# A change to a kernel

A Trainium2 kernel in raw Bass. Each change is traced through the code before it is run; then its result is given, and at the end why.

## The inputs

From the reference program:

~~~python
D_MODEL = 2048
BATCH = 1
SEQ = 256
DEPTH = 4
N_MIXERS = 4
N_SSD = (DEPTH + 3) // 4
N_FOX = (DEPTH + 2) // 4
N_MLA = (DEPTH + 1) // 4
N_S5 = DEPTH // 4
ALPHA = (2.0 * DEPTH) ** 0.25
BETA = (8.0 * DEPTH) ** -0.25
LN_EPS = 1e-5
RMS_EPS = 1e-6
Q_BLOCK = 128
SSD_EXPAND = 2
SSD_D_INNER = SSD_EXPAND * D_MODEL
SSD_HEADDIM = 64
SSD_HEADS = SSD_D_INNER // SSD_HEADDIM
SSD_GROUPS = 8
SSD_STATE = 128
SSD_CONV = 4
SSD_CHUNK = 128
SSD_CONV_DIM = SSD_D_INNER + 2 * SSD_GROUPS * SSD_STATE
SSD_IN_DIM = SSD_D_INNER + SSD_CONV_DIM + SSD_HEADS
DT_PROJ_SCALE = 0.1
FOX_HEADS = 16
FOX_HEAD_DIM = D_MODEL // FOX_HEADS
FOX_WIDTH = FOX_HEADS * FOX_HEAD_DIM
FOX_IN_DIM = 4 * FOX_WIDTH + FOX_HEADS
FGATE_PROJ_SCALE = 0.1
MLA_HEADS = 16
MLA_Q_RANK = 512
MLA_KV_RANK = 512
MLA_NOPE = 128
MLA_ROPE = 64
MLA_V = 128
MLA_WIDTH = MLA_HEADS * MLA_V
MLA_IN_DIM = MLA_Q_RANK + MLA_KV_RANK + MLA_ROPE + MLA_WIDTH
ROPE_BASE = 10000.0
S5_WIDTH = D_MODEL
S5_GROUP = 16
def setup_inputs(seed=0):
    out = dict(first_inputs(seed))
    for name, value in second_inputs(seed + 1).items():
        if name != "x":
            out[name + "_2"] = value
    return out
def setup_inputs(seed=0):
    import zlib
    import numpy as np
    out = dict(_drawn_inputs(seed))
    spreads = {}
    factors = {'ssd_conv_b': 5.59,
     'ssd_norm_w': 8.0,
     'mla_q_norm': 8.0,
     'mla_kv_norm': 8.0,
     's5_lambda_re': 64.0,
     's5_lambda_im': 64.0,
     's5_log_step': 64.0,
     's5_b_re': 64.0,
     's5_b_im': 64.0,
     's5_c_re': 64.0,
     's5_c_im': 64.0,
     's5_d': 6.666,
     's5_w_glu': 2.892,
     's5_b_glu': 8.0,
     'g_mix_2': 3.149,
     'diff_lambda_2': 4.531,
     'diff_subln_2': 5.566,
     'g_cross_2': 8.0,
     'g_mem_2': 8.0,
     'g_ffn_2': 4.094,
     'conv_b_2': 28.654,
     'g_final_2': 7.703}
    for name, (base, spread) in spreads.items():
        noise = np.random.default_rng([zlib.crc32(name.encode()), seed]).standard_normal(out[name].shape)
        drawn = base * np.exp(spread * noise) if base else spread * noise
        out[name] = jnp.asarray(drawn.astype(out[name].dtype))
    for name, factor in factors.items():
        out[name] = (out[name] * factor).astype(out[name].dtype)
    return out
~~~

## The kernel

This version passes the check below. Parts that the changes do not touch are left out, as marked.

~~~python
from contextlib import ExitStack
import numpy as np
import concourse.bass as bass
from concourse import mybir
F32 = mybir.dt.float32
F32R = mybir.dt.float32r
I32 = mybir.dt.int32
ACT = mybir.ActivationFunctionType
ALU = mybir.AluOpType
AX = mybir.AxisListType
P = 128
T = 256
TT = T // P
D = 2048
KC = D // P
N = 512
SLOT = 4 * N
RAWS = 2
PARTS = 4
LEAD = 3
# ... lines 21 to 24 left out
SSD_GROUPS, SSD_HEADS, SSD_INNER = 8, 64, 4096
# ... lines 26 to 29 left out
FOX_SLOT = SSD_GROUPS * 16 + 1
# ... lines 31 to 35 left out
FFN_SLOT = CROSS_SLOT + 8
SLOTS = FFN_SLOT + 11 * 12
def weight_stream(w):
    stream = np.zeros((SLOTS, P, SLOT), np.float32)
# ... lines 40 to 50 left out
    def columns(m, *ranges, rows=D):
        for r in range(0, rows, 4 * P):
            put(*[(m, r, 4, c, n) for c, n in ranges])
    def rows(m, r, k):
        for c in range(0, D, N):
            put((m, r, k, c, N))
    def narrow(m):
# ... lines 58 to 72 stand in the diff
            columns(w["fox_w_in"], *[(i * D + h * P, P) for i in range(4)])
            if h == 0:
                narrow(w["fox_w_in"][:, 4 * D:])
            if b and h == 4 * b + 1:
                rows(w["fox_w_out"], (b - 1) * N, 4)
    rows(w["fox_w_out"], 3 * N, 4)
# ... lines 79 to 120 left out
    for h in range(MIX_HEADS):
        q, step = mix_columns(h)
# ... lines 123 to 150 left out
C_ID, C_TRI, C_TRIQ, C_ONES = 0, 128, 256, 384
# ... lines 152 to 155 left out
C_NHALF = C_FREQ + 32
CONSTS = C_NHALF + 64
# ... lines 158 to 183 left out
def arrays(w):
# ... lines 185 to 188 left out
    con, hot, add = shape_constants()
# ... lines 190 to 221 left out
class At:
    def __init__(self, first, step=0, it=None):
        self.first, self.step, self.it = first, step, it
    def plus(self, k):
        return At(self.first + k, self.step, self.it)
    def half(self):
        assert self.step % 2 == 0
        return At(self.first // 2, self.step // 2, self.it)
    def times(self, k):
        return At(self.first * k, self.step * k, self.it)
    def value(self):
        return self.first if self.it is None else self.it * self.step + self.first
def wait(engine, sem, at, k=0):
    at = at.plus(k) if isinstance(at, At) else At(at + k)
    if at.it is not None:
        assert at.step + at.first > 0
        engine.wait_ge(sem, at.value())
    elif at.first > 0:
        engine.wait_ge(sem, at.first)
class Claims:
    def __init__(self):
        self.used, self.local, self.step, self.it = [0, 0], [0, 0], (0, 0), None
    def loop(self, it, step, start=1):
        self.it, self.step, self.local, self.start = it, step, [0, 0], start
    def end(self, iterations):
        assert self.local == list(self.step), self.local
        self.used = [u + iterations * s for u, s in zip(self.used, self.step)]
        self.loop(None, (0, 0))
    def claim(self, pair):
        if self.it is None:
            self.used[pair] += 1
            return At(self.used[pair] - 1)
        self.local[pair] += 1
        return At(self.used[pair] - self.start * self.step[pair] + self.local[pair] - 1, self.step[pair], self.it)
# ... lines 256 to 258 left out
def program(nc, a, keep):
    def sb(name, shape, dt=F32, within=keep):
        return within.enter_context(nc.sbuf_tensor(name, shape, dt))
    def sem(name):
        return keep.enter_context(nc.semaphore(name))
    acc = sb("acc", [P, TT, D])
    XH = sb("XH", [P, KC, T], F32R)
    XL = sb("XL", [P, KC, T], F32R)
    raw = sb("raw", [P, RAWS, SLOT])
# ... lines 268 to 271 left out
    con = sb("con", [P, CONSTS])
# ... lines 273 to 289 left out
    ident = con[:, C_ID:C_ID + P]
# ... lines 291 to 297 left out
    with ExitStack() as s:
        natbc = sb("natbc", [P, TT, 256], within=s)
        natx = sb("natx", [P, TT, N], within=s)
        natz = sb("natz", [P, TT, N], within=s)
# ... lines 302 to 313 left out
        acsg = sb("acsg", [P, TT, E8], within=s)
        acs = sb("acs", [P, TT, 64], within=s)
# ... lines 316 to 412 left out
    bank = [banks[:, i, :] for i in range(8)]
    pairs = [(bank[0], bank[1]), (bank[2], bank[3])]
    COPIES = 32
    acs_dram = nc.dram_tensor("acs_scratch", [SSD_HEADS, T], F32, kind="Internal").ap()
    cum_dram = nc.dram_tensor("cum_scratch", [FOX_HEADS, T], F32, kind="Internal").ap()
    rvec_dram = nc.dram_tensor("rvec_scratch", [COPIES, MIX_HEADS, N], F32, kind="Internal").ap()
    raw_loaded = [sem(f"raw_loaded{i}") for i in range(RAWS)]
    hi_ready = sem("hi_ready")
    lo_ready = sem("lo_ready")
# ... lines 422 to 427 stand in the diff
    xt_done = sem("xt_done")
    xh_ready = sem("xh_ready")
# ... lines 430 to 446 left out
    dt_ready = sem("dt_ready")
# ... lines 448 to 554 left out
    coT_done = sem("coT_done")
    coh_ready = sem("coh_ready")
# ... lines 557 to 562 stand in the diff
        return 4 * 384 if r < 8 or (r - 8) % 12 < 8 else 2 * N
    EARLY = {x + LEAD for x in (FOX_SLOT, MLA_SLOT, S5_SLOT, MIX_SLOT, CROSS_SLOT, FFN_SLOT)}
    def split_high(act, n, early=False):
        if n.it is None and (n.first >= SLOTS or (n.first in EARLY and not early)):
            return
        wait(act, raw_loaded[n.first % RAWS], n.half().times(16), 16)
        wait(act, slots_used, n, 1 - PARTS)
        at = slice(0, slot_width(n))
        nc.scalar.activation(WH[:, n.first % PARTS, at], raw[:, n.first % RAWS, at], ACT.Copy).then_inc(hi_ready, 1)
    def split_low(dve, n, early=False):
        if n.it is None and (n.first >= SLOTS or (n.first in EARLY and not early)):
            return
        wait(dve, hi_ready, n, 1)
        at = slice(0, slot_width(n))
        nc.vector.tensor_tensor(WL[:, n.first % PARTS, at], raw[:, n.first % RAWS, at],
                                WH[:, n.first % PARTS, at].bitcast(F32), ALU.subtract).then_inc(lo_ready, 1)
    def first_lows(pool, slot, r):
        pool.wait_ge(src_ready, 4 * (r - 1) + 2)
        for n in range(slot, slot + 2):
            pool.wait_ge(hi_ready, n + 1)
            pool.wait_ge(lo_ready, n)
# ... lines 584 to 588 left out
            ins.then_inc(lo_ready, 1)
    def products(pe, n, chunks, width, pair, first, last, xh=XH, xl=XL, k0=0, cols=None, done=True, only=None,
                 tts=range(TT)):
        wait(pe, lo_ready, n, 1)
        place = n.first % PARTS
        wh = WH[:, place, 0:chunks * width].rearrange("p (k n) -> p k n", k=chunks)
        wl = WL[:, place, 0:chunks * width].rearrange("p (k n) -> p k n", k=chunks)
        lo, hi = cols or (0, width)
        for k in only or range(chunks):
            for tt in tts:
                out = pairs[pair][tt][:, lo:hi]
                at = slice(tt * P, tt * P + P)
                start, stop = first and k == 0, last and k == chunks - 1
                nc.tensor.matmul(out, xh[:, k0 + k, at], wh[:, k, lo:hi], start=start, stop=False)
                nc.tensor.matmul(out, xh[:, k0 + k, at], wl[:, k, lo:hi], start=False, stop=False)
                ins = nc.tensor.matmul(out, xl[:, k0 + k, at], wh[:, k, lo:hi], start=False, stop=stop)
        if done:
            ins.then_inc(slots_used, 1)
    def products_across(pe, n, pair, s, ks=range(4)):
        wait(pe, lo_ready, n, 1)
# ... lines 609 to 621 left out
    def out_products_of(pe, claims, n, c, pair, chunks=4, first=0):
        wait(pe, free[pair], claims.claim(pair))
        products(pe, n.plus(c), chunks, N, pair, True, True, YH, YL, k0=first)
    def begin_half(pe, claims, slot, chunks, begun, c, upto):
        if begun[c] == 0 and c % 2 == 0:
            wait(pe, free[c // 2], claims.claim(c // 2))
        half_products(pe, At(slot + c), chunks, bank[c][:, :], 0, range(begun[c], upto))
        begun[c] = upto
    def last_products(pe, claims, slot, i, source, chunks=4, begun=(0, 0, 0, 0)):
        for tt in range(TT):
            for c in range(4):
                if c % 2 == 0 and (tt or not begun[c]):
                    wait(pe, free[c // 2], claims.claim(c // 2))
# ... lines 635 to 640 left out
    def half_products(pe, n, chunks, out, tt, ks):
        wait(pe, lo_ready, n, 1)
# ... lines 643 to 651 left out
    def first_products(pe, claims, n, width, pair, i, source):
        wait(pe, free[pair], claims.claim(pair))
        for s in range(2):
            pe.wait_ge(xl_ready, 8 * i + s + 1)
            products(pe, n.plus(s), 4, width, pair, s == 0, False, k0=4 * s, tts=(0,), done=False)
        turn_groups(pe, i, source, 4, 6)
        for s in range(2):
            pe.wait_ge(xl_ready, 8 * i + 4 + s + 1)
            products(pe, n.plus(s), 4, width, pair, s == 0, False, k0=4 * s, tts=(1,))
            turn_groups(pe, i, source, 6 + s, 7 + s)
        pe.wait_ge(xl_ready, 8 * i + 7)
        products(pe, n.plus(2), 4, width, pair, False, False, k0=8)
        pe.wait_ge(xl_ready, 8 * i + 8)
        products(pe, n.plus(3), 4, width, pair, False, True, k0=12)
    def add_half(dve, slot, tt, c):
# ... lines 667 to 673 left out
        if c % 2:
            ins.then_inc(free[c // 2], 1)
# ... lines 676 to 678 left out
    def add_out(dve, n, c, pair):
        wait(dve, slots_used, n, c + 1)
        for tt in range(TT):
            at = acc[:, tt, c * N:c * N + N]
            ins = nc.vector.tensor_tensor(at, at, pairs[pair][tt][:, :], ALU.add)
        ins.then_inc(free[pair], 1)
    def evacuate(act, dst, pair, n, width=N):
        wait(act, slots_used, n, 1)
        for tt in range(TT):
            ins = nc.scalar.activation(dst[:, tt, 0:width], pairs[pair][tt][:, 0:width], ACT.Copy)
        ins.then_inc(free[pair], 1)
# ... lines 690 to 694 left out
    def narrow_products(pe, n, out):
        wait(pe, lo_ready, n, 1)
        place = n.first % PARTS
        wh = WH[:, place, :].rearrange("p (k n) -> p k n", k=KC)
        wl = WL[:, place, :].rearrange("p (k n) -> p k n", k=KC)
        for k in range(KC):
            nc.tensor.matmul(out, wh[:, k, :], XH[:, k, :], start=k == 0, stop=False)
            nc.tensor.matmul(out, wl[:, k, :], XH[:, k, :], start=False, stop=False)
            ins = nc.tensor.matmul(out, wh[:, k, :], XL[:, k, :], start=False, stop=k == KC - 1)
        ins.then_inc(slots_used, 1)
    def turn_groups(pe, i, source, lo, hi):
        for q in range(lo, hi):
# ... lines 707 to 713 stand in the diff
            for k in range(4):
                ins = nc.tensor.transpose(bank[4 + q % 4][:, k * P:k * P + P],
                                          source[:, tt, (c + k) * P:(c + k + 1) * P], ident)
            ins.then_inc(xt_done, 1)
    def turn_high(act, i, lo=0, hi=8):
        for q in range(lo, hi):
            tt, c = q // 4, 4 * (q % 4)
            if i == 5:
                act.wait_ge(slots_used, CKV_SLOT + 2 * (q % 4) + 2)
            act.wait_ge(xt_done, 8 * i + q + 1)
            nc.scalar.activation(XH[:, c:c + 4, tt * P:tt * P + P],
                                 bank[4 + q % 4][:, :].rearrange("p (k t) -> p k t", k=4), ACT.Copy).then_inc(xh_ready, 1)
    def turn_low(dve, i, lo=0, hi=8):
        for q in range(lo, hi):
            tt, c = q // 4, 4 * (q % 4)
            dve.wait_ge(xh_ready, 8 * i + q + 1)
            at = (slice(None), slice(c, c + 4), slice(tt * P, tt * P + P))
            nc.vector.tensor_tensor(XL[at], bank[4 + q % 4][:, :].rearrange("p (k t) -> p k t", k=4),
                                    XH[at].bitcast(F32), ALU.subtract).then_inc(xl_ready, 1)
    def scale_residual(dve):
        for tt in range(TT):
            nc.vector.tensor_scalar(acc[:, tt, :], acc[:, tt, :], ALPHA, None, ALU.mult)
        dve.drain()
# ... lines 737 to 740 left out
        for tt in range(TT):
            nc.vector.bn_stats(stats[:, tt, c, :], source[:, tt, c * N:c * N + N])
    def last_out(dve, slot, i, norm, begun=False):
# ... lines 744 to 754 left out
        if i is not None:
            turn_low(dve, i, 2, 6)
            dve.wait_ge(lo_ready, slot + 3 + LEAD)
# ... lines 758 to 775 left out
    def aggregate(dve, tt, of=stats):
# ... lines 777 to 795 left out
        def norm(dve, tt, of=stats):
# ... lines 797 to 814 left out
        for tt in range(TT):
# ... lines 816 to 825 left out
    def load_norm(pool, r):
        if r > 1:
            pool.wait_ge(src_ready, 4 * (r - 1))
        pool.dma_start(gain[:, :], a["gains"][r - 1, :].partition_broadcast(P)).then_inc(norm_loaded, 16)
        if r in LAYER_NORMS:
            pool.dma_start(offs[:, :], a["ln_b"][LAYER_NORMS.index(r), :].partition_broadcast(P)).then_inc(norm_loaded, 16)
    def ssd_tensor(pe, claims):
# ... lines 833 to 846 left out
        def diagonal(g, c):
# ... lines 848 to 850 left out
                wait(pe, state_ready, g, 1)
            for e in range(E8):
# ... lines 853 to 881 stand in the diff
                    source = natx[:, tt, k * P:k * P + P] if k < 4 else natbc[:, tt, (k - 4) * P:(k - 3) * P]
                    ins = nc.tensor.transpose(bank[4 + k // 2][:, (k % 2) * T + tt * P:(k % 2) * T + tt * P + P],
# ... lines 884 to 890 stand in the diff
                    nc.tensor.transpose(bank[4 + tt][:, k * P:k * P + P], xc[:, k, tt * P:tt * P + P], ident)
            nc.tensor.transpose(bank[6][:, 0:P], xc[:, 4, 0:P], ident).then_inc(back_done, 1)
            for c in range(TT):
# ... lines 894 to 929 stand in the diff
            act.drain().then_inc(dt_rows, 1)
        def high_out(g):
            wait(act, yt_done, g, 1)
            for k in range(4):
                ins = nc.scalar.activation(YH[:, k, :], bank[6 + k // 2][:, (k % 2) * T:(k % 2) * T + T], ACT.Copy,
                                           scale=nwg(g, k))
            ins.then_inc(yh_ready, 1)
# ... lines 937 to 994 stand in the diff
    def nwg(g, k):
        if g.it is None:
            return nw[:, 4 * g.first + k:4 * g.first + k + 1]
        return nw[:, bass.ds(g.it * 4 + (4 * g.first + k), 1)]
    def ssd_vector(dve):
        dve.wait_ge(params_loaded, 16 * 5)
        nc.vector.tensor_scalar(hrow[:, :], hrow[:, :], 0.5, None, ALU.mult)
        def time_steps(n):
            wait(dve, slots_used, n, 1)
# ... lines 1004 to 1009 stand in the diff
            nc.vector.reciprocal(t4, acsT)
            nc.vector.scalar_tensor_tensor(acsT, acsT, -1.0, t2, ALU.add, ALU.subtract)
            dve.drain()
            nc.vector.tensor_tensor(acsT, acsT, t4, ALU.mult)
            dve.drain()
            nc.vector.tensor_tensor(t3, t3, acsT, ALU.subtract)
            dve.drain()
            nc.vector.scalar_tensor_tensor(t1, t1, 0.0, t3, ALU.max, ALU.add)
            dve.drain()
            nc.vector.tensor_scalar(dtaT, t1, hcol[:, 1:2], -1.0, ALU.mult, ALU.mult)
            nc.vector.tensor_scalar(dtT, t1, 0.5, None, ALU.mult)
            dve.drain()
            for c in range(TT):
                nc.vector.tensor_tensor_scan(acsT[:, c * P:c * P + P], ones[0:64, :], dtaT[:, c * P:c * P + P], 0.0,
                                             ALU.mult, ALU.add)
            dve.drain().then_inc(dt_asked, 1)
        def time_columns():
            dve.wait_ge(dt_turned, 1)
            for i, x in enumerate((dt, acs, ea)):
                ins = nc.vector.tensor_copy(x[:, :, :].rearrange("p t h -> p (t h)"), bank[6][:, i * P:i * P + P])
            ins.then_inc(dt_ready, 1)
            dve.drain()
        def heads(x, g, lo=0, n=E8):
            if g.it is None:
                return x[:, g.first * E8 + lo:g.first * E8 + lo + n]
            return x[:, bass.ds(g.it * E8 + (g.first * E8 + lo), n)]
# ... lines 1036 to 1046 left out
        def seg(g, k):
# ... lines 1048 to 1051 left out
            for e in range(4):
                h = 4 * half + e
                ins = nc.vector.tensor_scalar(decay[:, k % 2, e, :], arow[:, h, c * P:c * P + P],
                                              acsg[:, c, h:h + 1], 0.0, ALU.subtract, ALU.min)
            ins.then_inc(seg_ready, 1)
        def weighted(g, k):
            c, half = k // 2, k % 2
# ... lines 1059 to 1074 stand in the diff
                bc = slice(32 + g.first, 48, 8)
                nc.vector.tensor_copy(cwg[:, :, 4:6], cw[:, :, bc])
            else:
                xs = bass.ds(g.it * 4, 4)
# ... lines 1079 to 1090 stand in the diff
                    b = bank[4 + k // 2][:, (k % 2) * T:(k % 2) * T + T]
                    if j == 0:
                        ins = nc.vector.tensor_scalar(xc[:, k, :], b, cwg[:, 3, k:k + 1], cwg[:, 4, k:k + 1],
                                                      ALU.mult, ALU.add)
                    else:
# ... lines 1096 to 1111 stand in the diff
                                        wide(heads(dt[:, tt, :], g)), ALU.mult)
                nc.vector.tensor_tensor(by_head(dx[:, tt, :]), by_head(bank[4 + tt][:, :]),
                                        wide(heads(hrow[:, :], g)), ALU.mult)
            dve.drain()
            nc.vector.tensor_tensor(by_head(xdte[:, :]), by_head(xdt[:, 0, :]), wide(heads(ea[:, 0, :], g)),
                                    ALU.mult).then_inc(xdt_ready, 1)
            wait(dve, cb_done, g, 1)
# ... lines 1119 to 1149 stand in the diff
                                           natz[:, :, :].rearrange("p t n -> p (t n)"), ALU.add, ALU.mult)
            wait(dve, ydiag_done, g.times(2), 2)
            nc.vector.tensor_tensor(yn[:, 1, :], bank[5][:, :], dx[:, 1, :], ALU.add).then_inc(y_read, 1)
            wait(dve, yoff_done, g, 1)
            nc.vector.tensor_tensor(by_head(xdte[:, :]), by_head(bank[4][:, :]), wide(heads(ea[:, 1, :], g)),
# ... lines 1155 to 1158 left out
            nc.vector.tensor_tensor(yn[:, :, :], yn[:, :, :], natz[:, :, :], ALU.mult).then_inc(gated, 1)
            wait(dve, squared, g, 1)
            nc.vector.tensor_scalar(powin[:, 0:TT], ss[:, :], 1.0 / (4 * N), RMS_EPS, ALU.mult,
                                    ALU.add).then_inc(pow_asked, 1)
            wait(dve, pow_done, g, 1)
# ... lines 1164 to 1172 stand in the diff
    def load_decay_rows(pool, g):
        if g.it is None:
            rows = acs_dram[g.first * E8:g.first * E8 + E8, :]
        else:
            wait(pool, seg_ready, g.times(4))
            rows = acs_dram[bass.ds(g.times(E8).value(), E8), :]
        pool.dma_start(arow[:, :, :].rearrange("p h t -> p (h t)"),
                       rows.rearrange("h t -> (h t)").partition_broadcast(P)).then_inc(arow_loaded, 16)
    def ssd_pool(pool):
        pool.wait_ge(dt_rows, 1)
# ... lines 1183 to 1188 stand in the diff
        power(pool, At(SSD_GROUPS))
        served_pool[0] += SSD_GROUPS
# ... lines 1191 to 1212 left out
    def scores(pe, m, kind):
# ... lines 1214 to 1217 left out
        for c in range(2 if kind == "diff" else 1):
            rows = slice(64 * c, 64 * c + 64) if kind == "diff" else slice(0, P)
# ... lines 1220 to 1244 left out
        for tt in range(TT):
            ins = nc.tensor.transpose(bank[7][:, T + tt * P:T + tt * P + P], yh[:, tt, :], ident)
        ins.then_inc(headT_done, 1)
    def head_to_sbuf(act, m, p, pair, n, kind):
        wait(act, slots_used, n, 1)
        wait(act, head_ready, m, -1)
        for tt in range(TT):
            ins = nc.scalar.activation(nat[:, p, tt, 0:WIDTH[kind]], pairs[pair][tt][:, 0:WIDTH[kind]], ACT.Copy)
        ins.then_inc(free[pair], 1)
# ... lines 1254 to 1331 left out
        for tt in range(TT):
# ... lines 1333 to 1350 left out
        for tt in range(TT):
# ... lines 1352 to 1358 left out
    def fox_tensor(pe, claims):
# ... lines 1360 to 1368 left out
        def body(m, n, first):
            o = 0
            for h in range(4):
# ... lines 1372 to 1375 left out
                else:
                    wait(pe, free[pair], claims.claim(pair))
# ... lines 1378 to 1406 left out
    def last_heads_tensor(pe, claims, m, kind, slot, i, source, chunks=4, begun=None):
# ... lines 1408 to 1477 left out
    def fox_vector(dve):
        def forget_gates(n):
            dve.wait_ge(params_loaded, 16 * 6)
# ... lines 1481 to 1544 left out
    def mla_tensor(pe, claims):
        first_products(pe, claims, At(MLA_SLOT), N, 0, 2, acc)
        wait(pe, free[1], claims.claim(1))
# ... lines 1548 to 1551 left out
        wait(pe, free[1], claims.claim(1))
        products(pe, At(z), 4, N, 1, True, False)
        pe.wait_ge(kpe_rows, 1)
        for tt in range(TT):
# ... lines 1556 to 1569 left out
        for tt in range(TT):
# ... lines 1571 to 1575 left out
        def up_queries(n, pair):
            wait(pe, free[pair], claims.claim(pair))
# ... lines 1578 to 1598 left out
        def body(m, n):
# ... lines 1600 to 1604 left out
            wait(pe, free[1], claims.claim(1))
# ... lines 1606 to 1745 left out
    def mla_vector(dve):
        dve.wait_ge(params_loaded, 16 * 8)
# ... lines 1748 to 1751 left out
        for tt in range(TT):
# ... lines 1753 to 1890 left out
    def s5_tensor(pe, claims):
        def across(i, ks=range(4)):
            pair, s = BLOCK5[i]
            if s == 0 and ks[0] == 0:
                wait(pe, free[pair], claims.claim(pair))
# ... lines 1896 to 1964 left out
        def gate(j, i, pair):
            wait(pe, free[pair], claims.claim(pair))
# ... lines 1967 to 1979 left out
    def s5_scalar(act):
# ... lines 1981 to 2023 left out
        def keep_z(b):
            act.wait_ge(slots_used, n + 16 + 4 * b + 4)
            pair = b % 2
            nc.scalar.activation(z5[:, 4 * b:4 * b + 4, :].rearrange("p c t -> p (c t)"),
                                 banks[:, 2 * pair:2 * pair + 2, :].rearrange("p b n -> p (b n)"),
                                 ACT.Copy).then_inc(free[pair], 1)
# ... lines 2030 to 2037 left out
        stack(0, (1, 4), range(16)).then_inc(free[0], 1)
        for c in range(CHUNKS5):
# ... lines 2040 to 2048 left out
            if 2 <= c < 8:
# ... lines 2050 to 2052 left out
                else:
                    stack(b, (0, 4), range(8, 16)).then_inc(free[b % 2], 1)
# ... lines 2055 to 2076 left out
        def glu(j, pair, last):
            nc.scalar.activation(tz5[:, :, :], z5[:, 4 * j:4 * j + 4, :], ACT.Tanh, scale=0.5).then_inc(ztanh_ready, 1)
            act.wait_ge(slots_used, n + last + 1)
# ... lines 2080 to 2082 left out
            ins.then_inc(free[pair], 1)
            act.drain().then_inc(gtanh5_ready, 1)
        def high_gated(j, last):
            act.wait_ge(o5_ready, j + 1)
            if last:
                act.wait_ge(slots_used, n + last)
# ... lines 2089 to 2111 left out
    def s5_vector(dve):
# ... lines 2113 to 2190 left out
        dve.wait_ge(xt_done, 32)
# ... lines 2192 to 2255 left out
        for tt in range(TT):
# ... lines 2257 to 2356 left out
    def memory_tensor(pe, claims):
        for j in range(2):
            wait(pe, free[j], claims.claim(j))
# ... lines 2360 to 2366 left out
        wait(pe, free[1], claims.claim(1))
# ... lines 2368 to 2375 left out
    def memory_scalar(act):
# ... lines 2377 to 2389 left out
        ins.then_inc(free[1], 1)
        act.drain().then_inc(kT_ready, 1)
    def memory_vector(dve):
# ... lines 2393 to 2405 left out
        dve.wait_ge(xt_done, 40)
        for tt in range(TT):
# ... lines 2408 to 2415 left out
    def memory_pool(pool):
# ... lines 2417 to 2431 left out
        for q in range(0, P, COPIES):
            for lo, keys, first in ((0, P, 255), (P, T, 127)):
                rows = bass.AP(rvec_dram.tensor, first - q, [[MIX_HEADS * N - 1, COPIES], [N, MIX_HEADS], [1, keys]])
                pool.dma_start(toep[q:q + COPIES, :, lo:lo + keys], rows).then_inc(toep_loaded, 16)
        load_norm(pool, 7)
    def mix_tensor(pe, claims):
        def body(m, n, kind, before, first):
            for h in range(2):
# ... lines 2440 to 2442 left out
                wait(pe, free[h], claims.claim(h))
# ... lines 2444 to 2530 left out
    def cross_tensor(pe, claims):
# ... lines 2532 to 2553 left out
        wait(pe, free[1], claims.claim(1))
# ... lines 2555 to 2587 left out
    def cross_vector(dve):
# ... lines 2589 to 2607 left out
        for tt in range(TT):
# ... lines 2609 to 2611 left out
        ins.then_inc(free[1], 1)
# ... lines 2613 to 2620 left out
    def ffn_tensor(pe, claims):
# ... lines 2622 to 2630 left out
        def body(i, n, first):
            if first:
                first_products(pe, claims, n, N, 0, 7, src)
            else:
                wait(pe, free[0], claims.claim(0))
# ... lines 2636 to 2644 left out
            else:
                wait(pe, free[1], claims.claim(1))
# ... lines 2647 to 2650 left out
            if not first:
                for c in range(1, 4):
                    out_products_of(pe, claims, n.plus(4), c, 1 - c % 2)
                wait(pe, free[1], claims.claim(1))
# ... lines 2655 to 2694 left out
    def ffn_vector(dve):
# ... lines 2696 to 2745 left out
        with dve.Fori(1, FF_BLOCKS) as it:
            body(At(0, 1, it), At(FFN_SLOT - 4, 12, it), False)
        hidden(At(FF_BLOCKS - 1))
        low(At(FF_BLOCKS - 1))
        last_out(dve, SLOTS - 4, None, rms_norm(9, acc, src))
# ... lines 2751 to 2761 stand in the diff
        sp.wait_ge(lo_ready, SLOTS - RAWS)
        sp.dma_start(raw[:, (SLOTS - 1) % RAWS, :], a["stream"][SLOTS - 1]).then_inc(raw_loaded[(SLOTS - 1) % RAWS], 16)
        for tt in range(TT):
            sp.wait_ge(src_ready, 32 + 2 * tt + 2)
            sp.dma_start(a["y"][tt * P:tt * P + P, :], src[:, tt, :]).then_inc(out_stored, 16)
# ... lines 2767 to 2778 stand in the diff
        norm_powers(pool, FOX_SLOT, 1)
        load_norm(pool, 2)
# ... lines 2781 to 2788 left out
        pool.dma_start(angi[:, :], a["positions"]).then_inc(params_loaded, 16)
        pool.dma_start(latw[:, :], a["lat_w"].rearrange("o h -> (o h)").partition_broadcast(P)).then_inc(params_loaded, 16)
# ... lines 2791 to 2809 left out
        load_norm(pool, 8)
        norm_powers(pool, FFN_SLOT, 8)
        load_norm(pool, 9)
        pool.dma_start(fw[:, :, :], a["ff_taps"]).then_inc(fw_loaded, 16)
        norm_powers(pool)
    @block.scalar
    def _(act):
# ... lines 2817 to 2823 stand in the diff
        s5_scalar(act)
        memory_scalar(act)
        turn_high(act, 5, 0, 6)
        split_high(act, At(MIX_SLOT + LEAD), True)
        turn_high(act, 5, 6, 8)
# ... lines 2829 to 2831 left out
    @block.vector
    def _(dve):
# ... lines 2834 to 2842 stand in the diff
        fox_vector(dve)
        dve.wait_ge(xt_done, 24)
        scale_residual(dve)
# ... lines 2846 to 2856 left out
        claims = Claims()
# ... lines 2858 to 2870 left out
    data = arrays(inputs)
# ... lines 2872 to 2878 left out
~~~

## The check

Each version is built for the chip and then run in the instruction-level simulator with its race detector on. The run must end, and the outputs must be finite and agree with the reference within bounds. A version can fail by a data race, a semaphore race, a deadlock, NaN or inf, wrong values, a read of memory that it has not written, or a refusal by the build. The simulator fills memory that was never written with NaN and refuses most reads of bytes that still belong to an earlier tile. The race detector takes semaphore waits and drains, with what follows from them, as order. Queue order serves between TensorE's matmuls and transposes, except in the row-tile case below; on another engine it does not order a compute instruction's write after an earlier compute instruction's read, whatever the distance. It also counts as data races, when nothing orders them, two engines on one PSUM bank and 32-partition quadrant, reads included; two matmuls from different row tiles of one tiling mode into one bank and quadrant; and two Pool instructions in which different Q7 cores both read or both write the same 16 partitions, the cores being counted from each operand's start partition. A wait on an engine's compute instruction covers its earlier compute instructions. Most reads of SBUF or PSUM bytes last written under another tensor's name are refused, padding included.

## Change 1, to the kernel above

~~~diff
--- before.py
+++ after.py
@@ -58,15 +58,18 @@
         stream[at[0]].reshape(P, KC, P)[:, :, :m.shape[1]] = m.reshape(KC, P, -1).transpose(1, 0, 2)
         at[0] += 1
     g = w["ssd_w_in"]
-    for i in range(SSD_GROUPS + 1):
-        if i < SSD_GROUPS:
-            columns(g, (8192 + i * P, P), (9216 + i * P, P))
-            if i == 0:
-                narrow(g[:, 10240:])
-            columns(g, (4096 + i * N, N))
-            columns(g, (i * N, N))
+    def shared(i):
+        columns(g, (8192 + i * P, P), (9216 + i * P, P))
+    shared(0)
+    narrow(g[:, 10240:])
+    for i in range(SSD_GROUPS):
+        columns(g, (4096 + i * N, N))
+        columns(g, (i * N, N))
         if i:
             rows(w["ssd_w_out"], (i - 1) * N, 4)
+        if i + 1 < SSD_GROUPS:
+            shared(i + 1)
+    rows(w["ssd_w_out"], (SSD_GROUPS - 1) * N, 4)
     assert at[0] == FOX_SLOT
     for b in range(5):
         for h in range(4 * b, min(4 * b + 4, FOX_HEADS)):
@@ -422,6 +425,7 @@
     slots_used = sem("slots_used")
     free = [sem("pair0_free"), sem("pair1_free")]
     params_loaded = sem("params_loaded")
+    ident_loaded = sem("ident_loaded")
     x_loaded = [sem(f"x_loaded{tt}") for tt in range(TT)]
     norm_loaded = sem("norm_loaded")
     src_ready = sem("src_ready")
@@ -557,6 +561,9 @@
     col_ready = sem("col_ready")
     fw_loaded = sem("fw_loaded")
     def slot_width(n):
+        i = n.first + n.step * (n.it is not None)
+        if i < 4 or i < FOX_SLOT - 16 and (i - 1) % 16 >= 12:
+            return SLOT // 2
         r = n.first + n.step - MIX_SLOT
         if not 0 <= r < CROSS_SLOT - MIX_SLOT:
             return SLOT
@@ -707,7 +714,7 @@
             tt, c = q // 4, 4 * (q % 4)
             if i == 0:
                 pe.wait_ge(x_loaded[tt], 16)
-                pe.wait_ge(params_loaded, 80)
+                pe.wait_ge(ident_loaded, 16)
             else:
                 pe.wait_ge(src_ready, 4 * turn_after[i] + 2 * tt + c // 8 + 1)
             wait(pe, xl_ready, 8 * i + q - 3)
@@ -853,29 +860,21 @@
                 ins = nc.tensor.matmul(bank[4 + c][:, e * 64:e * 64 + 64], em[:, c, e, :],
                                        xdt[:, c, e * 64:e * 64 + 64], start=True, stop=True)
             ins.then_inc(ydiag_done, 1)
-        def group(g, n, first):
-            if first:
-                first_products(pe, claims, n, 256, 0, 0, acc)
-            else:
-                wait(pe, free[0], claims.claim(0))
-                for s in range(4):
-                    products(pe, n.plus(s), 4, 256, 0, s == 0, s == 3, k0=4 * s)
-            if first:
-                narrow_products(pe, n.plus(4), bank[7][:, 0:T])
-                n = n.plus(1)
-            else:
+        def group(g, n, first, last):
+            if not first:
                 turn_out(g.plus(-1))
             wait(pe, free[1], claims.claim(1))
             for s in range(4):
-                products(pe, n.plus(4 + s), 4, N, 1, s == 0, s == 3, k0=4 * s)
+                products(pe, n.plus(s), 4, N, 1, s == 0, s == 3, k0=4 * s)
             if first:
                 turn_rows()
-                pe.wait_ge(dt_ready, 1)
             wait(pe, free[0], claims.claim(0))
-            products(pe, n.plus(8), 4, N, 0, True, False)
+            products(pe, n.plus(4), 4, N, 0, True, False)
             wait(pe, nat_ready, g.times(2), 1)
             wait(pe, y_read, g.times(3))
-            if not first:
+            if first:
+                pe.wait_ge(dt_ready, 1)
+            else:
                 wait(pe, yl_ready, g)
             for k in range(6):
                 for tt in range(TT):
@@ -884,7 +883,7 @@
                                               source, ident)
             ins.then_inc(turned, 1)
             for s in range(1, 4):
-                products(pe, n.plus(8 + s), 4, N, 0, False, s == 3, k0=4 * s)
+                products(pe, n.plus(4 + s), 4, N, 0, False, s == 3, k0=4 * s)
             wait(pe, x_silu, g, 1)
             for tt in range(TT):
                 for k in range(4):
@@ -894,36 +893,47 @@
                 ins = nc.tensor.matmul(bank[7][:, c * P:c * P + P], xc[:, 4, c * P:c * P + P],
                                        xc[:, 5, c * P:c * P + P], start=True, stop=True)
             ins.then_inc(cb_done, 1)
-            o = n.plus(12)
-            if not first:
-                out_products_of(pe, claims, o, 0, 1)
-            if not first:
-                out_products_of(pe, claims, o, 1, 0)
-            if not first:
-                out_products_of(pe, claims, o, 2, 1)
+            o = n.plus(8)
+            if first:
+                wait(pe, free[1], claims.claim(1))
+            for c in range(3):
+                if first:
+                    products(pe, o.plus(c), 4, 256, 1, c == 0, False, k0=4 * c)
+                else:
+                    out_products_of(pe, claims, o, c, 1 - c % 2)
             diagonal(g, 0)
             wait(pe, bnat_ready, g, 1)
             nc.tensor.matmul(bank[5][:, :], bnat[:, :], xdte[:, :], start=True, stop=True).then_inc(state_done, 1)
-            if not first:
+            if first:
+                products(pe, o.plus(3), 4, 256, 1, False, True, k0=12)
+            else:
                 out_products_of(pe, claims, o, 3, 0)
             diagonal(g, 1)
             wait(pe, y_read, g.times(3), 1)
             nc.tensor.matmul(bank[4][:, :], xc[:, 5, P:T], state[:, :], start=True, stop=True).then_inc(yoff_done, 1)
-        group(At(0), At(0), True)
-        with pe.Fori(1, SSD_GROUPS) as it:
+            if not first and not last:
+                wait(pe, free[0], claims.claim(0))
+                for s in range(4):
+                    products(pe, n.plus(12 + s), 4, 256, 0, s == 0, s == 3, k0=4 * s)
+        first_products(pe, claims, At(0), 256, 0, 0, acc)
+        narrow_products(pe, At(4), bank[7][:, 0:T])
+        group(At(0), At(5), True, False)
+        with pe.Fori(1, SSD_GROUPS - 1) as it:
             claims.loop(it, (4, 3))
-            group(At(0, 1, it), At(-3, 16, it), False)
-            claims.end(SSD_GROUPS - 1)
+            group(At(0, 1, it), At(1, 16, it), False, False)
+            claims.end(SSD_GROUPS - 2)
+        group(At(SSD_GROUPS - 1), At(1 + 16 * (SSD_GROUPS - 1)), False, True)
         turn_out(At(SSD_GROUPS - 1))
         wait(pe, yl_ready, SSD_GROUPS)
         last_products(pe, claims, FOX_SLOT - 4, 1, acc)
     def ssd_scalar(act):
-        def time_steps():
+        def time_steps_one():
             act.wait_ge(dt_asked, 1)
             nc.scalar.activation(t2, t2, ACT.Exp, scale=-1.0)
             nc.scalar.activation(hcol[:, 1:2], hcol[:, 1:2], ACT.Exp)
             act.drain()
             nc.scalar.activation(t3, t2, ACT.Ln, bias=1.0).then_inc(dt_exp, 1)
+        def time_steps_two():
             act.wait_ge(dt_asked, 2)
             nc.scalar.activation(eaT[:, 0:P], acsT[:, 0:P], ACT.Exp, scale=-1.0, bias=acsT[:, P - 1:P])
             nc.scalar.activation(eaT[:, P:T], acsT[:, P:T], ACT.Exp)
@@ -937,58 +947,63 @@
         def exps(g, k):
             wait(act, seg_ready, g.times(4), k + 1)
             nc.scalar.activation(decay[:, k % 2, :, :], decay[:, k % 2, :, :], ACT.Exp).then_inc(decay_ready, 1)
-        def group(g, n, first):
+        def group(g, n, first, last):
+            if not first:
+                high_out(g.plus(-1))
             for s in range(4):
                 split_high(act, n.plus(s + LEAD))
             wait(act, gated, g)
-            evacuate(act, natbc, 0, n.plus(3), 256)
-            if first:
-                time_steps()
-                split_high(act, n.plus(4 + LEAD))
-                n = n.plus(1)
-            else:
-                high_out(g.plus(-1))
-            for s in range(4, 8):
-                split_high(act, n.plus(s + LEAD))
-            evacuate(act, natx, 1, n.plus(7))
+            evacuate(act, natx, 1, n.plus(3))
             act.drain().then_inc(nat_ready, 1)
-            for s in range(8, 10):
+            for s in range(4, 6):
                 split_high(act, n.plus(s + LEAD))
             wait(act, conv_ready, g, 1)
             wait(act, ydiag_done, g.times(2))
             nc.scalar.activation(em[:, :, :, :].rearrange("p c e t -> p (c e t)")[:, 0:6 * T],
                                  xc[:, :, :].rearrange("p k t -> p (k t)"), ACT.Tanh, scale=0.5).then_inc(tanh_ready, 1)
-            split_high(act, n.plus(10 + LEAD))
+            split_high(act, n.plus(6 + LEAD))
             wait(act, back_done, g, 1)
             wait(act, state_done, g)
             nc.scalar.activation(bnat[:, :], bank[6][:, 0:P], ACT.Copy).then_inc(bnat_ready, 1)
-            split_high(act, n.plus(11 + LEAD))
+            split_high(act, n.plus(7 + LEAD))
             wait(act, normed, g)
-            evacuate(act, natz, 0, n.plus(11))
+            evacuate(act, natz, 0, n.plus(7))
             exps(g, 0)
-            if not first:
-                split_high(act, n.plus(12 + LEAD))
+            split_high(act, n.plus(8 + LEAD))
             act.drain()
             nc.scalar.activation(tz[:, :, :], natz[:, :, :], ACT.Tanh, scale=0.5).then_inc(nat_ready, 1)
             exps(g, 1)
-            if not first:
-                split_high(act, n.plus(13 + LEAD))
+            split_high(act, n.plus(9 + LEAD))
             exps(g, 2)
-            if not first:
-                split_high(act, n.plus(14 + LEAD))
+            split_high(act, n.plus(10 + LEAD))
             wait(act, state_done, g, 1)
             wait(act, yoff_done, g)
             nc.scalar.activation(state[:, :], bank[5][:, :], ACT.Copy, scale=0.25).then_inc(state_ready, 1)
             exps(g, 3)
-            if not first:
-                split_high(act, n.plus(15 + LEAD))
+            split_high(act, n.plus(11 + LEAD))
+            if first:
+                evacuate(act, natbc, 1, n.plus(11), 256)
+            elif not last:
+                split_high(act, n.plus(12 + LEAD))
             wait(act, gated, g, 1)
             for tt in range(TT):
                 ins = nc.scalar.activation(tz[:, tt, :], yn[:, tt, :], ACT.Square, accum_out=ss[:, tt:tt + 1])
             act.drain().then_inc(squared, 1)
-        group(At(0), At(0), True)
-        with act.Fori(1, SSD_GROUPS) as it:
-            group(At(0, 1, it), At(-3, 16, it), False)
+            if not first and not last:
+                for s in range(13, 16):
+                    split_high(act, n.plus(s + LEAD))
+                evacuate(act, natbc, 0, n.plus(15), 256)
+        for s in range(1, 3):
+            split_high(act, At(s + LEAD))
+        evacuate(act, natbc, 0, At(3), 256)
+        split_high(act, At(3 + LEAD))
+        time_steps_one()
+        split_high(act, At(4 + LEAD))
+        time_steps_two()
+        group(At(0), At(5), True, False)
+        with act.Fori(1, SSD_GROUPS - 1) as it:
+            group(At(0, 1, it), At(1, 16, it), False, False)
+        group(At(SSD_GROUPS - 1), At(1 + 16 * (SSD_GROUPS - 1)), False, True)
         wait(act, slots_used, FOX_SLOT - 4)
         high_out(At(SSD_GROUPS - 1))
         last_splits(act, FOX_SLOT - 4, 1)
@@ -1004,6 +1019,8 @@
             nc.vector.tensor_scalar(t1, bank[7][0:64, 0:T], hcol[:, 0:1], None, ALU.add)
             dve.drain()
             nc.vector.scalar_tensor_tensor(t2, t1, -1.0, t1, ALU.mult, ALU.max).then_inc(dt_asked, 1)
+            split_low(dve, At(3 + LEAD))
+            split_low(dve, At(4 + LEAD))
             dve.wait_ge(dt_exp, 1)
             nc.vector.tensor_scalar(acsT, t2, 1.0, None, ALU.add)
             dve.drain()
@@ -1059,16 +1076,8 @@
             wait(dve, decay_ready, g.times(4), k + 1)
             nc.vector.tensor_tensor(em[:, c, 4 * half:4 * half + 4, :], decay[:, k % 2, :, :],
                                     cbm[:, c:c + 1, :].to_broadcast([P, 4, P]), ALU.mult).then_inc(m_ready, 1)
-        def group(g, n, first):
-            for s in range(4):
-                split_low(dve, n.plus(s + LEAD))
-            if first:
-                time_steps(n.plus(4))
-                for s in range(4, 9):
-                    split_low(dve, n.plus(s + LEAD))
-                n = n.plus(1)
-                time_columns()
-            else:
+        def group(g, n, first, last):
+            if not first:
                 low_out(g.plus(-1))
             if g.it is None:
                 xs = slice(4 * g.first, 4 * g.first + 4)
@@ -1079,12 +1088,20 @@
                 for j in range(2):
                     nc.vector.tensor_copy(cwg[:, :, 4 + j:5 + j], cw[:, :, bass.ds(g.it + (32 + 8 * j), 1)])
             nc.vector.tensor_copy(cwg[:, :, 0:4], cw[:, :, xs])
-            for c in range(TT):
-                nc.vector.tensor_copy(acsg[:, c, :], heads(acs[:, c, :], g))
+            if not first:
+                for c in range(TT):
+                    nc.vector.tensor_copy(acsg[:, c, :], heads(acs[:, c, :], g))
+            for s in range(2):
+                split_low(dve, n.plus(s + LEAD))
             if first:
-                dve.drain()
-            for s in range(4, 4 if first else 8):
+                time_columns()
+                for c in range(TT):
+                    nc.vector.tensor_copy(acsg[:, c, :], heads(acs[:, c, :], g))
+            for s in range(2, 4):
                 split_low(dve, n.plus(s + LEAD))
+            if first:
+                dve.wait_ge(xt_done, 8)
+                scale_residual(dve)
             wait(dve, turned, g, 1)
             for j in range(4):
                 for k in range(6):
@@ -1096,16 +1113,16 @@
                         ins = nc.vector.scalar_tensor_tensor(xc[:, k, j:T], b[:, 0:T - j], cwg[:, 3 - j, k:k + 1],
                                                              xc[:, k, j:T], ALU.mult, ALU.add)
                 if j == 1:
-                    split_low(dve, n.plus(8 + LEAD))
+                    split_low(dve, n.plus(4 + LEAD))
                 if j < 3:
                     dve.drain()
             ins.then_inc(conv_ready, 1)
-            split_low(dve, n.plus(9 + LEAD))
+            split_low(dve, n.plus(5 + LEAD))
             wait(dve, tanh_ready, g, 1)
             flat = xc[:, :, :].rearrange("p k t -> p (k t)")
             nc.vector.scalar_tensor_tensor(flat, em[:, :, :, :].rearrange("p c e t -> p (c e t)")[:, 0:6 * T], 1.0,
                                            flat, ALU.add, ALU.mult).then_inc(x_silu, 1)
-            split_low(dve, n.plus(10 + LEAD))
+            split_low(dve, n.plus(6 + LEAD))
             wait(dve, back_done, g, 1)
             for tt in range(TT):
                 nc.vector.tensor_tensor(by_head(xdt[:, tt, :]), by_head(bank[4 + tt][:, :]),
@@ -1119,31 +1136,31 @@
             nc.vector.tensor_tensor(cbm[:, :, :], bank[7][:, 0:T].rearrange("p (c t) -> p c t", c=TT),
                                     triq.unsqueeze(1).to_broadcast([P, TT, P]), ALU.mult).then_inc(cb_ready, 1)
             seg(g, 0)
-            split_low(dve, n.plus(11 + LEAD))
+            split_low(dve, n.plus(7 + LEAD))
             weighted(g, 0)
-            o = n.plus(12)
-            if not first:
-                split_low(dve, n.plus(12 + LEAD))
+            o = n.plus(8)
+            split_low(dve, n.plus(8 + LEAD))
             seg(g, 1)
             if not first:
                 add_out(dve, o, 0, 1)
             weighted(g, 1)
-            if not first:
-                split_low(dve, n.plus(13 + LEAD))
+            split_low(dve, n.plus(9 + LEAD))
             seg(g, 2)
             if not first:
                 add_out(dve, o, 1, 0)
             weighted(g, 2)
+            split_low(dve, n.plus(10 + LEAD))
             if not first:
-                split_low(dve, n.plus(14 + LEAD))
                 add_out(dve, o, 2, 1)
             wait(dve, ydiag_done, g.times(2), 1)
             nc.vector.tensor_tensor(yn[:, 0, :], bank[4][:, :], dx[:, 0, :], ALU.add).then_inc(y_read, 1)
             seg(g, 3)
             weighted(g, 3)
+            split_low(dve, n.plus(11 + LEAD))
             if not first:
-                split_low(dve, n.plus(15 + LEAD))
                 add_out(dve, o, 3, 0)
+                if not last:
+                    split_low(dve, n.plus(12 + LEAD))
             wait(dve, nat_ready, g.times(2), 2)
             nc.vector.scalar_tensor_tensor(natz[:, :, :].rearrange("p t n -> p (t n)"),
                                            tz[:, :, :].rearrange("p t n -> p (t n)"), 1.0,
@@ -1164,9 +1181,16 @@
             for tt in range(TT):
                 ins = nc.vector.tensor_scalar(yn[:, tt, :], yn[:, tt, :], powout[:, tt:tt + 1], 0.5, ALU.mult, ALU.mult)
             ins.then_inc(normed, 1)
-        group(At(0), At(0), True)
-        with dve.Fori(1, SSD_GROUPS) as it:
-            group(At(0, 1, it), At(-3, 16, it), False)
+            if not first and not last:
+                for s in range(13, 16):
+                    split_low(dve, n.plus(s + LEAD))
+        for s in range(1, 3):
+            split_low(dve, At(s + LEAD))
+        time_steps(At(4))
+        group(At(0), At(5), True, False)
+        with dve.Fori(1, SSD_GROUPS - 1) as it:
+            group(At(0, 1, it), At(1, 16, it), False, False)
+        group(At(SSD_GROUPS - 1), At(1 + 16 * (SSD_GROUPS - 1)), False, True)
         low_out(At(SSD_GROUPS - 1))
         asked["pow"] += SSD_GROUPS
         last_out(dve, FOX_SLOT - 4, 1, layer_norm(1))
@@ -1183,6 +1207,7 @@
         pool.dma_start(acs_dram, acsT).then_inc(acs_stored, 16)
         pool.wait_ge(acs_stored, 16)
         load_decay_rows(pool, At(0))
+        load_norm(pool, 1)
         with pool.Fori(1, SSD_GROUPS) as it:
             load_decay_rows(pool, At(0, 1, it))
             power(pool, At(0, 1, it))
@@ -2751,11 +2776,18 @@
     block = keep.enter_context(nc.Block())
     @block.sync
     def _(sp):
-        for tt in range(TT):
+        def load_x(tt):
             sp.dma_start(acc[:, tt, :], a["x"][tt * P:tt * P + P, :]).then_inc(x_loaded[tt], 16)
-        for s in range(RAWS):
-            sp.dma_start(raw[:, s, :], a["stream"][s]).then_inc(raw_loaded[s], 16)
-        with sp.Fori(1, SLOTS // RAWS) as it:
+        def load_shared(n):
+            sp.dma_start(raw[:, n % RAWS, 0:SLOT // 2], a["stream"][n, :, 0:SLOT // 2]).then_inc(raw_loaded[n % RAWS], 16)
+        load_x(0)
+        for n in range(RAWS):
+            load_shared(n)
+        load_x(1)
+        for n in range(RAWS, 2 * RAWS):
+            sp.wait_ge(lo_ready, n - RAWS + 1)
+            load_shared(n)
+        with sp.Fori(2, SLOTS // RAWS) as it:
             for s in range(RAWS):
                 sp.wait_ge(lo_ready, it * RAWS + (s + 1 - RAWS))
                 sp.dma_start(raw[:, s, :], a["stream"][bass.ds(it * RAWS + s, 1), :, :].rearrange("s p n -> (s p) n")).then_inc(raw_loaded[s], 16)
@@ -2767,12 +2799,13 @@
         sp.wait_ge(out_stored, 32)
     @block.gpsimd
     def _(pool):
-        pool.dma_start(con[:, :], a["con"]).then_inc(params_loaded, 16)
+        pool.dma_start(ident, a["con"][:, C_ID:C_ID + P]).then_inc(ident_loaded, 16)
+        pool.wait_ge(x_loaded[1], 16)
+        pool.dma_start(con[:, C_TRI:CONSTS], a["con"][:, C_TRI:CONSTS]).then_inc(params_loaded, 16)
         pool.dma_start(hrow[:, :], a["ssd_rows"].rearrange("o h -> (o h)").partition_broadcast(P)).then_inc(params_loaded, 16)
         pool.dma_start(hcol[:, :], a["ssd_cols"]).then_inc(params_loaded, 16)
         pool.dma_start(cw[:, :, :], a["ssd_taps"]).then_inc(params_loaded, 16)
         pool.dma_start(nw[:, :], a["ssd_norm"]).then_inc(params_loaded, 16)
-        load_norm(pool, 1)
         pool.wait_ge(params_loaded, 80)
         ssd_pool(pool)
         pool.dma_start(fcol[:, :], a["fox_bias"]).then_inc(params_loaded, 16)
@@ -2817,7 +2850,9 @@
         turn_high(act, 0, 0, 4)
         for n in range(LEAD):
             split_high(act, At(n))
-        turn_high(act, 0, 4, 8)
+        turn_high(act, 0, 4, 6)
+        split_high(act, At(LEAD))
+        turn_high(act, 0, 6, 8)
         ssd_scalar(act)
         fox_scalar(act)
         mla_scalar(act)
@@ -2834,9 +2869,9 @@
         turn_low(dve, 0, 0, 4)
         for n in range(LEAD):
             split_low(dve, At(n))
-        turn_low(dve, 0, 4, 8)
-        dve.wait_ge(xt_done, 8)
-        scale_residual(dve)
+        turn_low(dve, 0, 4, 6)
+        split_low(dve, At(LEAD))
+        turn_low(dve, 0, 6, 8)
         ssd_vector(dve)
         dve.wait_ge(xt_done, 16)
         scale_residual(dve)
~~~

### Trace

1. Hunks.
- weight_stream: the shared B/C columns of group i+1 move behind group i.
- New semaphore `ident_loaded`; PE turns of i=0 wait on it, not on `params_loaded`.
- `slot_width`: half width for shared slots.
- ssd_tensor: shared products move to the end of a group (pair 1 in group 0, pair 0 in the loop); `dt_ready` is awaited later; the last group is peeled.
- ssd_scalar: `time_steps` split, `natbc` evacuated a group ahead, splits renumbered.
- ssd_vector: `time_steps`, `time_columns`, `acsg` and `scale_residual` move; one drain goes.
- Pool: `load_norm(pool, 1)` later, `con` in two DMAs.
- sync: x and slots interleaved, half loads for slots 0 to 3, loop from 2.
- scalar/vector blocks: slot 3 split among turns.

2. Stream layout. Shared(0) fills 0-3, narrow 4, x 5-8, z 9-12, shared(1) 13-16. Group g≥1 has base 1+16g: x +0..3, z +4..7, out +8..11, shared +12..15. Group 7 starts at 113, out6 is 121-124, out7 125-128, total 129 = `FOX_SLOT`. PE uses 0-3, 4, then `At(5)` with 5..16, `At(1, 16, it)` from 17 to 112, and 113-124. Every slot is used once in order, so `slots_used` equals the slot index.

3. Does every split occur once, in order? ACT: 0,1,2,3 in the block, 4,5, then 6, 7, and group 0 (n=5) 8..19. Loop trip 1 (n=17) gives 20..35, trip 6 (n=97) 100..115, last (n=113) 116..127. DVE: 0..3, 4,5, 6 and 7 inside `time_steps`, then 8..19, 20..35 and so on. Both lists agree, and both end at 127 as before the change (old 109+18).

4. Is the width right in the loop? For s=9, first=13, step=16: i=29, 28%16=12, half. s=12: i=32, half. s=13: i=33, 0, full. s=8: i=28, 11, full. Slots 109-112 are below 113 and are half; 125-128 are full. Products of width 256 read 4*256=1024 columns, exactly `SLOT // 2`. The unwritten upper halves of `raw` and `WH` are not read before slot 4 brings full rows.

5. SP. Slot 2 waits `lo_ready` 1, slot 3 waits 2, slots 4 and 5 (it=2) wait 3 and 4. Each lets the previous low of the same raw half finish, and a low follows its high. `raw_loaded[1]` for slot 3 is 16+16=32, matching two loads. x1 is issued before any wait, so Pool's `x_loaded[1]` wait ends.

6. Startup deadlock? PE products of slots 0 and 1 on tt=0 precede turns 4,5. ACT turns 4,5, splits 3, then turns 6,7; DVE mirrors it. Slot 3's load needs `lo_ready` 2, given earlier by DVE. Turn 6 needs products of slot 0 and `xl_ready` 5, both before DVE's slot 3. No cycle.

7. time steps. DVE waits `slots_used` 5, raises `dt_asked`, then needs high 6 (issued before `time_steps_one`) and high 7 (after it, needing `dt_asked` 1 and `slots_used` 4). Then `dt_exp`. PE x products need lows 5-8; low 8 needs high 8 (`slots_used` 5) after `time_steps_two`. Low 9 needs high 9, `slots_used` 6. `time_columns` waits `dt_turned`, which comes after slot 8. The chain runs through.

8. Bank 6 hazard with `dt_ready` later: between `turn_rows` and that wait PE writes only banks 0,1 for slot 9. The transposes into 4-6 follow `pe.wait_ge(dt_ready, 1)`. Bank 7 of the narrow product is rewritten only after `x_silu`.

9. Removed drain in group 0. `cwg` is copied before `time_columns`, which ends in a drain. `acsg` is copied after that drain, and `scale_residual` contains `dve.drain()` after its loop. Both are covered. In later groups `cwg` and `acsg` precede low n+4, PE waits `lo_ready` n+5 for slot n+4 before `turned`, and DVE waits `turned`; that orders them by semaphores. Overwriting `acsg` follows `decay_ready`, which followed the last seg.

10. `scale_residual`: writes `acc` after `xt_done` 8, so after all eight turn groups, which themselves followed both x loads. First reader is `add_out` in group 1, past the drain.

11. Claims. Before the loop: pair 0 twice (slots 0-3, z), pair 1 twice (x, shared(1)). Per trip pair 0: z, out1, out3, shared = 4; pair 1: x, out0, out2 = 3, matching `(4, 3)`. Trip 1 pair 0 waits 2-4+4=2, pair 1 waits 2-3+3=2; frees by then are natbc, natz and natx, natbc. The end count uses 6 trips, as `Fori(1, 7)` makes. The last group claims 3 and 3.

12. Does the early `natbc` write race with PE's transposes? ACT has waited `conv_ready` g+1, raised by DVE after `turned` g+1. Ordered. The next read follows `nat_ready`, raised by a drain behind the evacuation.

13. Steady trip for a cycle: out2 needs `add_out` 0, which DVE does after seg 1. High n+14 needs `slots_used` n+11, reached at out2. Low n+15 precedes `gated`, so shared products wait only on `add_out` 3 and ready lows. Highs n+16..18 need slots n+12..14 done. PE then waits for `normed`, independent of those highs. ACT's `high_out` needs `yt_done`, the first thing PE does. Group 0: slot 16 needs low 16, made before seg 1. No cycle.

14. `turn_out` earlier: banks 6,7 were last read before `normed`; the next transposes still wait `yl_ready`. `YH`/`YL` are rewritten after `yt_done`, which follows the previous out products on PE's queue.

15. `con`: both DMAs cover 0-128 and 128-`CONSTS`; five DMAs still give 80. DVE waits 80 before `hrow`; ACT reads `hcol` after `dt_asked`; `nw` follows through `yt_done`. `load_norm(1)` keeps its count, well before `layer_norm(1)`.

16. Peeled group 7 takes static branches: `slice(32 + g.first, 48, 8)` is 39,47, two elements by ordinary slicing, matching `4:6`. The Trainium skill does not say how the builder counts a slice that does not divide evenly. `seg`'s wait and `low_out` are left out; both take At values.

17. Weighing: no fault found. Riskiest new access is the `natbc` evacuation a group early, closed by `wait(act, conv_ready, g, 1)`; next is the late `acsg` copy, closed by the drain in `scale_residual`. The forecast is a pass.

Verdict before the run: it passes the check (chance of passing: 84 in 100).

### Result

The version passed the check. It also gave the right result on a Trainium2 chip.

## Why change 1 passed

A near version read memory that it had not written, or went out of bounds:

~~~text
RuntimeError: Attempt to read data for sbuf tensor raw (id: 9) accessed memory that's partially uninitialized
~~~

From that version to this one:

~~~diff
--- before.py
+++ after.py
@@ -562,4 +562,7 @@
     fw_loaded = sem("fw_loaded")
     def slot_width(n):
+        i = n.first + n.step * (n.it is not None)
+        if i < 4 or i < FOX_SLOT - 16 and (i - 1) % 16 >= 12:
+            return SLOT // 2
         r = n.first + n.step - MIX_SLOT
         if not 0 <= r < CROSS_SLOT - MIX_SLOT:
~~~

The place most easily broken is the start of the weight stream. `load_shared` fills only `raw[:, n % RAWS, 0:SLOT // 2]`, columns 0 to 1023 of 2048, for slots 0 to 3. Until slot 4 arrives, nothing in the printed code writes the upper half of either `raw` place. `split_high` reads `raw[..., at]` with `at = slice(0, slot_width(n))`, and `split_low` uses the same width.

The line `if i < 4 or i < FOX_SLOT - 16 and (i - 1) % 16 >= 12: return SLOT // 2` makes both stop at column 1024. The products of `first_products(pe, claims, At(0), 256, 0, 0, acc)` need no more: 4 chunks of 256 are 1024 columns.

The near version differs in just those lines. There slot 0 gives r below 0, so `slot_width` returns `SLOT`, and a split reads 1024 columns that were never written. The message names `raw` and "partially uninitialized". It names no instruction; the slot 0 activation in `split_high` is the likely one.

The deciding rule, that most reads of never-written bytes are refused, comes from the check and the message. Only `i < 4` is needed for it: the SP `Fori` loads from slot 4 on bring full rows, so the modulo clause, which hits 13 to 16, 29 to 32, up to 109 to 112, only shortens the splits.

The trace in hindsight. The forecast was right. Step 4 decided it: half width for the first slots, "4*256=1024 columns, exactly `SLOT // 2`", and upper halves not read before slot 4 brings full rows. The near run confirms that risk, although step 17 ranked the `natbc` evacuation as riskier. Recounted and holding: `FOX_SLOT` 129, splits ending at 127, slot 3's `raw_loaded` of 32, SP waits of 3 and 4 at it=2, and claims of 4 and 3 per trip. Step 8 relies on the left-out body of `turn_rows`, step 14 on that of `turn_out`, and step 16 left open the wait in `seg` and how the builder counts `slice(32 + g.first, 48, 8)`. The pass settles those doubts for this version in the simulator, and the chip run gave the right result.

To carry over. When a change shortens a load into a shared buffer, check that every reader of that buffer takes no more than the shortened width for those slots, until the rest has been written.
